# A change to a kernel

A Trainium2 kernel in Tile for eight cores. Each change is traced through the code before it is run; then its result is given, and at the end why.

## The inputs

From the reference program:

~~~python
D_MODEL = 1024
BATCH = 1
SEQ = 128
DEPTH = 2
DEC_BATCH = 1
DEC_SEQ = 256
PAST_LEN = 128
GRID_W = 64
N_EVEN = (DEPTH + 1) // 2
N_ODD = DEPTH // 2
D_CONV = D_MODEL // 2
CONV_W = 3
MLA_HEADS = 8
NOPE_DIM = 64
ROPE_DIM = 32
V_DIM = (D_MODEL // 2) // MLA_HEADS
QK_DIM = NOPE_DIM + ROPE_DIM
Q_RANK = 3 * D_MODEL // 8
KV_RANK = D_MODEL // 4
AX_FREQS = ROPE_DIM // 4
ROPE_BASE = 10000.0
Q_BLOCK = 128
EV_SPLITS = [D_CONV, 2 * D_CONV, 3 * D_CONV, 3 * D_CONV + Q_RANK, 3 * D_CONV + Q_RANK + KV_RANK]
EV_IN = 3 * D_CONV + Q_RANK + KV_RANK + ROPE_DIM
EV_MIX = D_CONV + MLA_HEADS * V_DIM
CHUNK = 128
D_GM = D_MODEL
GM_GROUPS = 8
GM_CH = D_GM // GM_GROUPS
N_EXPERTS = 16
N_GROUPS = 4
EXP_PER_GROUP = N_EXPERTS // N_GROUPS
TOP_K = 2
D_EXPERT = D_MODEL // 4
EPS = 1e-6
kernel_name = "hybrid_flow_prefix_conv_mla_gmlp_moe"
_drawn_inputs = setup_float32
def setup_float32(seed: int = 0) -> dict:
    key = jax.random.key(0)
    ks = iter(jax.random.split(key, 40))
    nrm = lambda shape, sc: jax.random.normal(next(ks), shape, jnp.float32) * sc
    D = D_MODEL
    return {
        "x_prompt": nrm((BATCH, SEQ, D), 1.0),
        "x_sample": nrm((DEC_BATCH, DEC_SEQ, D), 1.0),
        "cache_ckv": nrm((DEC_BATCH, N_EVEN, PAST_LEN, KV_RANK), 1.0),
        "cache_krope": nrm((DEC_BATCH, N_EVEN, PAST_LEN, ROPE_DIM), 1.0),
        "c": nrm((DEC_BATCH, D), 1.0),
        "c_ctx": nrm((D,), 1.0),
        "w_ada": nrm((DEPTH, D, 6 * D), 0.5 * D ** -0.5),
        "b_ada": nrm((DEPTH, 6 * D), 0.02),
        "g_mix": 1.0 + nrm((DEPTH, D), 0.02),
        "g_ffn": 1.0 + nrm((DEPTH, D), 0.02),
        "g_final": 1.0 + nrm((D,), 0.02),
        "ev_w_in": nrm((N_EVEN, D, EV_IN), D ** -0.5),
        "conv_w": nrm((N_EVEN, CONV_W, D_CONV), CONV_W ** -0.5),
        "q_norm_g": 1.0 + nrm((N_EVEN, Q_RANK), 0.02),
        "w_q_up": nrm((N_EVEN, Q_RANK, MLA_HEADS * QK_DIM), Q_RANK ** -0.5),
        "kv_norm_g": 1.0 + nrm((N_EVEN, KV_RANK), 0.02),
        "w_kv_up": nrm((N_EVEN, KV_RANK, MLA_HEADS * (NOPE_DIM + V_DIM)), KV_RANK ** -0.5),
        "ev_w_out": nrm((N_EVEN, EV_MIX, D), EV_MIX ** -0.5),
        "gm_w_in": nrm((N_ODD, D, 2 * D_GM), D ** -0.5),
        "gm_v_g": 1.0 + nrm((N_ODD, D_GM), 0.02),
        "gm_w_s": nrm((N_ODD, GM_GROUPS, CHUNK, CHUNK), CHUNK ** -0.5),
        "gm_b_s": 1.0 + nrm((N_ODD, GM_GROUPS, CHUNK), 0.02),
        "gm_w_out": nrm((N_ODD, D_GM, D), D_GM ** -0.5),
        "router_w": nrm((D, N_EXPERTS), D ** -0.5),
        "router_b": nrm((N_EXPERTS,), 0.01),
        "moe_w1": nrm((DEPTH, N_EXPERTS, D, D_EXPERT), D ** -0.5),
        "moe_w3": nrm((DEPTH, N_EXPERTS, D, D_EXPERT), D ** -0.5),
        "moe_w2": nrm((DEPTH, N_EXPERTS, D_EXPERT, D), D_EXPERT ** -0.5),
    }
def setup_float32(seed=0):
    import zlib
    import numpy as np
    out = dict(_drawn_inputs(seed))
    spreads = {}
    factors = {'cache_krope': 3.249,
     'g_final': 2.916,
     'q_norm_g': 8.0,
     'kv_norm_g': 3.053,
     'gm_v_g': 2.997,
     'gm_b_s': 3.735}
    for name, (base, spread) in spreads.items():
        noise = np.random.default_rng([zlib.crc32(name.encode()), seed]).standard_normal(out[name].shape)
        drawn = base * np.exp(spread * noise) if base else spread * noise
        out[name] = __import__('jax').numpy.asarray(drawn.astype(out[name].dtype))
    for name, factor in factors.items():
        out[name] = (out[name] * factor).astype(out[name].dtype)
    return out
def setup_inputs():
    return {k: jnp.asarray(v).astype(jnp.bfloat16) for k, v in setup_float32(0).items()}
~~~

## The kernel

This version passes the check below. Parts that the changes do not touch are left out, as marked.

~~~python
import numpy as np
from concourse import mybir
import concourse.bass as bass
BF = mybir.dt.bfloat16
F32 = mybir.dt.float32
HF = mybir.dt.float16
AF = mybir.ActivationFunctionType
OP = mybir.AluOpType
X = mybir.AxisListType.X
EPS = 1e-6
SC = 96.0 ** -0.5
C8 = ("core_a", "core_b", "hbm")
def input_shard_spec():
    return {
        "c": (None, C8),
        "c_ctx": (C8,),
        "w_ada": (None, C8, None),
        "conv_w": (None, None, C8),
        "w_kv_up": (None, None, C8),
        "gm_v_g": (None, C8),
        "gm_w_s": (None, C8, None, None),
        "gm_b_s": (None, C8, None),
# ... lines 23 to 41 left out
def kernel(tc, ins, outs):
    nc = tc.nc
    V, S, P, G, SP = nc.vector, nc.scalar, nc.tensor, nc.gpsimd, nc.sync
    groups = [list(range(8))]
    rope_dram = nc.inline_tensor(_rope_table(), name="rope_table")
    tri = np.zeros((48, 64), np.float32)
    for a in range(4):
        for i in range(4):
            for j in range(4):
                tri[:, a * 16 + i * 4 + j] = 1.0 if j < i else 0.0
    tri_dram = nc.inline_tensor(tri, name="tri_table")
    eye_np = np.zeros((128, 192), np.float32)
    eye_np[:, 0:128] = np.eye(128)
    rot = np.zeros((32, 32), np.float32)
    for a in range(2):
        for f in range(8):
            rot[a * 16 + 8 + f, a * 16 + f] = -1.0
            rot[a * 16 + f, a * 16 + 8 + f] = 1.0
    eye_np[64:96, 128:160] = np.eye(32)
    eye_np[96:128, 128:160] = rot
    eye_np[64:96, 160:192] = rot.T
    eye_np[96:128, 160:192] = np.eye(32)
    eye_dram = nc.inline_tensor(eye_np, name="eye_table")
    es = np.zeros((8, 16, 2, 128), np.float32)
    for r in range(8):
        for e in range(2):
            es[r, 2 * r + e, e] = 1.0
    esel_dram = nc.inline_tensor(es.reshape(8, 16, 256), name="expert_rows")
    def dep(inst, on):
        if on is not None:
            tc.add_manual_dep(
                inst.ins, on.ins.name,
                mybir.DependencyInfo(mybir.DependencyClass.Sync, mybir.DependencyReason.DATA),
                reason="order bulk load")
        return inst
    def after(inst, on):
        if on is not None:
            tc.add_manual_dep(
                inst.ins, on.ins.name,
                mybir.DependencyInfo(mybir.DependencyClass.NoSync, mybir.DependencyReason.DATA),
                reason="issue order")
        return inst
    def tables(name, on=None):
        return after(S.preload_act_table_set(name), on)
    with tc.sbuf_pool(name="sb", bufs=1) as sb, tc.sbuf_pool(name="wk", bufs=2) as wk, \
            tc.psum_pool(name="pa", bufs=4) as pa, tc.psum_pool(name="pb", bufs=2) as pb, \
            tc.psum_pool(name="pc", bufs=1) as pcp, \
            tc.manual_schedule(engines={
                mybir.EngineType.SP, mybir.EngineType.Pool, mybir.EngineType.PE,
                mybir.EngineType.DVE, mybir.EngineType.Activation}):
        def T(shape, dt, name, tag=None):
            return sb.tile(shape, dt, name=name, tag=tag or name)
        def PA(dt=F32, shape=(128, 384)):
            return pa.tile(list(shape), dt, tag="pa", name="pat")
        def PB(dt=F32, shape=(128, 384)):
            return pb.tile(list(shape), dt, tag="pb", name="pbt")
        cv = T([128, 2], BF, "cv")
        S.dma_start(out=cv[:, 1:2], in_=ins["c"][0].unsqueeze(1))
        G.dma_start(out=cv[:, 0:1], in_=ins["c_ctx"][:].unsqueeze(1))
        tables("natural_log_exp_and_others")
        eye = T([128, 192], F32, "eye")
        wada = [T([128, 6144], BF, "wada0", "wA"), None]
        for a, b in ((0, 768), (768, 2048)):
            SP.dma_start(out=wada[0][:, a:b], in_=ins["w_ada"][0, :, a:b])
        SP.dma_start(out=eye[:], in_=eye_dram[:])
        xo = T([48, 1024], BF, "xo")
        gid = G.partition_id()
        G.dma_start(out=xo[16:48, :], in_=ins["x_sample"][0, bass.ds(gid * 32, 32), :])
        G.dma_start(out=xo[0:16, :], in_=ins["x_prompt"][0, bass.ds(gid * 16, 16), :])
        vrs = {}
        vrow = {}
        def vload(q, nm, ap, n):
            vrs[nm] = T([n, 128], BF, "vr_" + nm)
            q.dma_start(out=vrs[nm][:], in_=ap)
        br = T([96, 128], BF, "br")
        SP.dma_start(out=br[:], in_=ins["b_ada"].rearrange("l (k p) -> (l k) p", p=128))
        vload(SP, "g_mix", ins["g_mix"].rearrange("l (k p) -> (l k) p", p=128), 16)
        wi = T([128, 8, 672], BF, "wi", "wB")
        def load_win(lo, n, hs_, on=None):
            for h in hs_:
                dep(SP.dma_start(out=wi[:, 4 * h:4 * h + 4, lo:lo + n],
                             in_=ins["ev_w_in"][0, 512 * h:512 * h + 512, 1536 + lo:1536 + lo + n].rearrange("(k p) m -> p k m", p=128)), on if h == hs_[0] else None)
        pid = SP.partition_id()
        load_win(384, 288, (0,))
        ropeo = T([128, 48], F32, "ropeo")
        def rsqrt(out, ssq, n):
            S.activation(out=out, in_=ssq, func=AF.Ln, scale=1.0 / n, bias=epst[0:out.shape[0], :])
            return S.activation(out=out, in_=out, func=AF.Exp, scale=-0.5)
        pay = [32, 48, 32, 16, 64]
        ada_s = [T([128, n], F32, "ada_s%d" % i) for i, n in enumerate(pay)]
        ada_r = [T([128, 8, n], F32, "ada_r%d" % i) for i, n in enumerate(pay)]
        md = [T([128, 48, 2], F32, "md%d" % l) for l in range(2)]
        kvs = T([128, 6, 48], HF, "kvs")
        kvr = T([128, 8, 6, 48], HF, "kvr")
        qs = T([128, 8, 48], F32, "qs")
        qr = T([128, 8, 48], F32, "qr")
        mix = [T([128, 8, 48], HF, "mix%d" % l, "mix") for l in range(2)]
        mixr = [T([128, 8, 48], HF, "mixr%d" % l) for l in range(2)]
        PC = ((0, 2), (2, 4), (4, 8))
        hs = [[T([128, b - a, 48], HF, "hs%d%d" % (i, a)) for a, b in (PC if i else ((0, 4), (4, 8)))] for i in range(4)]
        hall = [[T([128, 8, b - a, 48], HF, "hall%d%d" % (i, a)) for a, b in (PC if i else ((0, 4), (4, 8)))] for i in range(4)]
        def hk(i, k):
            j, (a, b) = [(j, p) for j, p in enumerate(PC) if p[0] <= k < p[1]][0]
            return hall[i][j][:, :, k - a, :]
        def piece(k):
            return [j for j, p in enumerate(PC) if p[0] <= k < p[1]][0]
        cs = [T([16, 48], HF, "cs%d" % l) for l in range(2)]
        crv = [T([16, 8, 48], HF, "crv%d" % l) for l in range(2)]
        YP = ((0, 2), (2, 4), (4, 6), (6, 7), (7, 8))
# ... lines 151 to 153 left out
        FP = ((0, 256), (256, 512), (512, 1024))
        fin_s = [T([48, b - a], BF, "fin_s%d" % a) for a, b in FP]
        fin_r = [T([48, 8, b - a], BF, "fin_r%d" % a) for a, b in FP]
        shared = ada_r + [kvr, qr] + mixr + [t for p in hall for t in p] + crv + [y for l in yr for y in l] + [sq_r] + fin_r
        with tc.collective(replica_groups=groups, shared_outs=[t[:] for t in shared], sems=36) as cc:
            sems = list(cc.sems)
            idh = T([128, 128], HF, "idh")
            ones = T([128, 128], BF, "ones")
            V.memset(ones[:], 1.0)
            sel = T([128, 64], BF, "sel")
            G.tensor_copy(out=sel[64:128, :], in_=eye[64:128, 128:192])
            kv32 = T([128, 3, 48], F32, "kv32")
            G.memset(kv32[0:64, 2, :], 0.0)
            cvp = T([128, 388], F32, "cvp")
            G.memset(cvp[:], 0.0)
            epst = T([128, 1], F32, "epst")
            V.memset(epst[:], EPS)
            def send(out, in_, **kw):
                s = sems.pop(0)
                n = cc.remote_dma_broadcast_einops(out, in_, remote_sem=s, **kw)
                cc.wait_inc(s, n, acquire=[out])
                return cc.last_trigger
            def flat(t):
                return t[:].rearrange("p k c -> p (k c)")
            def r8(ps):
                return ps.rearrange("p (r c) -> p r c", r=8)
            def split(hi, lo, src):
                a = S.copy(out=hi, in_=src)
                return a, V.tensor_tensor(out=lo, in0=src, in1=hi, op=OP.subtract)
            SEG = ((1, slice(16, 48), 32), (0, slice(0, 16), 16))
            zs = T([128, 384], BF, "zs")
            V.memset(zs[:], 0.0)
            def busy(n, ps=None):
                ps = ps or PB()
                for _ in range(n):
                    P.matmul(ps[:], lhsT=zs[:, 0:128], rhs=zs[:], start=True, stop=True)
            warm = pcp.tile([128, 384], F32, tag="pc1", name="warm")
            busy(10, warm)
            ce = T([128, 2], F32, "ce")
            S.activation(out=ce[:], in_=cv[:], func=AF.Exp, scale=-1.0)
# ... lines 194 to 198 left out
            V.tensor_copy(out=cT[:, 0, :], in_=c32[:])
            V.tensor_tensor(out=cT[:, 1, :], in0=c32[:], in1=cT[:, 0, :], op=OP.subtract)
            ident = T([128, 128], BF, "ident")
            V.tensor_copy(out=ident[:], in_=eye[:, 0:128])
            V.tensor_copy(out=idh[:], in_=eye[:, 0:128])
            def ada_mm(w, b0, nb, pm=None):
                pm = pm or PB()
                for m in range(nb):
                    P.matmul(pm[:, 4 * m:4 * m + 4], lhsT=w[:, (b0 + m) * 128:(b0 + m + 1) * 128],
                             rhs=cT[:].rearrange("p a b -> p (a b)"), start=True, stop=True)
                return pm
            def ada_red(i, nb, pm):
                ada.red = V.tensor_reduce(out=ada_s[i][:].rearrange("p (m v) -> p m v", v=2),
                                          in_=pm[:, 0:4 * nb].rearrange("p (m h v) -> p m v h", h=2, v=2), axis=X, op=OP.add)
                return send(ada_r[i][:], ada_s[i][:], repeat="R p f -> S p R f")
            def ada(i, l, b0, nb):
                return ada_red(i, nb, ada_mm(wada[l], b0, nb))
            def ada_sum(i, l, b0, nb, mid=lambda: None):
                m = md[l][:, b0:b0 + nb, :]
                V.tensor_reduce(out=m.rearrange("p m v -> p (m v)"), in_=ada_r[i][:].rearrange("p r f -> p f r"), axis=X, op=OP.add)
                mid()
                V.tensor_tensor(out=m, in0=m, in1=bt[:, l * 48 + b0:l * 48 + b0 + nb].unsqueeze(2).broadcast_to([128, nb, 2]), op=OP.add)
            tr_a0 = ada(0, 0, 0, 16)
            busy(2, warm)
            xown = [T([128, 4, 48], F32, "xown%d" % h, "xA%d" % h) for h in range(2)]
            pxo = []
            for h in range(2):
                ps = PA()
                for k in range(4):
                    P.matmul(ps[:, k * 48:(k + 1) * 48], lhsT=xo[:, (4 * h + k) * 128:(4 * h + k + 1) * 128], rhs=ident[0:48, 0:48],
                             start=True, stop=True)
                pxo.append(ps)
            wkv = T([128, 2, 128], BF, "wkv")
# ... lines 232 to 234 left out
            def rstd_begin():
                return pcp.tile([128, 48], F32, tag="pc0", name="pss_")
            def sq_act(x, n):
                sq_act.n += 1
                sq = T([128, 4, 48], HF, "sqo%d" % sq_act.n, "sqo%d" % (sq_act.n % 3))
                S.activation(out=sq[:, 0:n], in_=x, func=AF.Square)
                return sq
            sq_act.n = 0
            def sq_mm(ps, sq, n0, n, total=8, tok=False):
                for k in range(n):
                    if tok:
                        P.matmul(ps[0:48, 0:1], lhsT=sq[:, k, :], rhs=ones[:, 0:1], start=(n0 + k == 0), stop=(n0 + k == total - 1))
                        continue
                    P.matmul(ps[:], lhsT=ones[:], rhs=sq[:, k, :], start=(n0 + k == 0), stop=(n0 + k == total - 1))
            def rstd_end(ps, n=1024):
                r = wk.tile([128, 48], F32, name="rso")
                rsqrt(r[:], ps[:], n)
                return r
            def tokbc(r, n=8):
                return r[:].unsqueeze(1).broadcast_to([128, n, 48])
            def k4c(ps, n=4):
                return ps.rearrange("p (k c) -> p k c", k=n)
            sqx = [sq_act(k4c(pxo[h][:, 0:192]), 4) for h in range(2)]
            busy(2, warm)
            psx = rstd_begin()
            for h in range(2):
                sq_mm(psx, sqx[h], 4 * h, 4)
            rx = rstd_end(psx)
            load_win(384, 288, (1,), ada.red)
            dep(SP.dma_start(out=ropeo[:], in_=rope_dram[bass.ds(pid, 1)].rearrange("o p c -> (o p) c")), None)
            load_win(0, 384, (0, 1))
            cw = T([3, 64], BF, "cw")
            SP.dma_start(out=cw[:], in_=ins["conv_w"][0])
            ckc = T([128, 256], BF, "ckc")
            SP.dma_start(out=ckc[:], in_=ins["cache_ckv"][0, 0])
            krc = T([128, 64], BF, "krc")
            SP.dma_start(out=krc[:, 0:32], in_=ins["cache_krope"][0, 0])
            wqr = T([128, 3, 768], BF, "wqr", "hid")
            for k in range(3):
                SP.dma_start(out=wqr[:, k], in_=ins["w_q_up"][0, k * 128:(k + 1) * 128, :])
            vt = T([128, 48], F32, "vt")
            bt = T([128, 96], F32, "bt")
            cwt = T([128, 3], F32, "cwt")
            def vmake(nms):
                c0 = vmake.n
                ps = PB()
                for nm in nms:
                    n = vrs[nm].shape[0]
                    vrow[nm] = (vmake.n, vmake.n + n)
                    P.matmul(ps[:, vmake.n:vmake.n + n], lhsT=vrs[nm][:], rhs=ident[0:n, 0:n], start=True, stop=True)
                    vmake.n += n
                V.tensor_copy(out=vt[:, c0:vmake.n], in_=ps[:, c0:vmake.n])
            vmake.n = 0
            def vec(nm, l=0, n=8):
                a, _ = vrow[nm]
                return vt[:, a + l * n:a + (l + 1) * n]
            pvr = PB()
            P.matmul(pvr[:, 128:224], lhsT=br[:], rhs=ident[0:96, 0:96], start=True, stop=True)
            V.tensor_copy(out=bt[:], in_=pvr[:, 128:224])
            vmake(["g_mix"])
            busy(14, warm)
            def gains(l, kind, g, name):
                A = T([128, 8, 2], F32, name)
                V.scalar_tensor_tensor(out=A[:], in0=md[l][:, kind * 8:kind * 8 + 8, :], scalar=1.0,
                                       in1=vec(g, l).unsqueeze(2).broadcast_to([128, 8, 2]), op0=OP.add, op1=OP.mult)
                return A
            def widen(src, name):
                w = T([128, 8, 48], F32, name, name[:2])
                G.tensor_copy(out=w[:, :, 0:16], in_=src[:, :, 0:1].broadcast_to([128, 8, 16]))
                G.tensor_copy(out=w[:, :, 16:48], in_=src[:, :, 1:2].broadcast_to([128, 8, 32]))
                return w
            def mod(l, kind):
                return md[l][:, kind * 8:(kind + 1) * 8, :]
            xr = [T([128, 4, 48], F32, "xr%d" % h, "xa%d" % h) for h in range(2)]
            def xrm(h):
                V.tensor_tensor(out=xr[h][:], in0=k4c(pxo[h][:, 0:192]), in1=tokbc(rx, 4), op=OP.mult)
            ada_sum(0, 0, 0, 16, lambda: xrm(0))
            xrm(1)
            A0 = gains(0, 1, "g_mix", "A0m")
            h0 = [T([128, 4, 48], F32, "h0%d" % h, "h32%d" % h) for h in range(2)]
            h0l = [T([128, 4, 48], HF, "h0l%d" % h) for h in range(2)]
            for o in range(2):
                for j, sl, n in SEG:
                    for h in range(2):
                        kb = slice(4 * h, 4 * h + 4)
                        (V if j else G).tensor_tensor(
                            out=h0[h][:, :, sl], in0=(h0 if o else xr)[h][:, :, sl],
                            in1=(mod(0, 0) if o else A0[:])[:, kb, j:j + 1].broadcast_to([128, 4, n]), op=OP.add if o else OP.mult)
            for h in range(2):
                S.copy(out=hs[0][h][:], in_=h0[h][:])
            for h in range(2):
                hs_c = V.tensor_tensor(out=h0l[h][:], in0=h0[h][:], in1=hs[0][h][:], op=OP.subtract)
            send(hall[0][0][:], hs[0][0][:], repeat="R p k c -> S p R k c")
            for h in range(2):
                S.copy(out=flat(xown[h]), in_=pxo[h][:, 0:192])
            wr = T([128, 8, 64], BF, "wr")
            V.tensor_copy(out=wr[:].rearrange("p k (o f) -> p k o f", o=2), in_=wi[:, :, 640:672].unsqueeze(2).broadcast_to([128, 8, 2, 32]))
            def bulk(dst, src, on=None):
                dep(SP.dma_start(out=dst, in_=src), on)
            wq = T([128, 24, 128], BF, "wq", "w13_1")
            def wq_prep(k, parts=(0, 1)):
                src = wqr[:, k].rearrange("p (h m) -> p h m", h=8)
                dst = wq[:, 8 * k:8 * k + 8]
                if 0 in parts:
                    V.tensor_copy(out=dst[:, :, 0:96], in_=src)
                if 1 in parts:
                    V.tensor_copy(out=dst[:, :, 96:128], in_=src[:, :, 64:96])
            wq_prep(0)
            wq_prep(1)
            def proj2(ps, w, lo, n):
                for j, t in enumerate((hs[0], h0l)):
                    for k in range(8):
                        P.matmul(ps, lhsT=w[:, k, lo:lo + n], rhs=t[k // 4][:, k % 4, :], start=(j == 0 and k == 0), stop=(j == 1 and k == 7))
# ... lines 348 to 352 left out
            proj2(pkr[64:128, 0:48], wr, 0, 64)
            vmake(["kvg", "qg"])
            pskv = rstd_begin()
            sq_mm(pskv, sqk, 0, 2, 2)
# ... lines 357 to 362 left out
            ckT = T([128, 2, 128], HF, "ckT")
            pck = PB()
            for k in range(2):
                P.matmul(pck[:, k * 128:(k + 1) * 128], lhsT=ckc[:, k * 128:(k + 1) * 128], rhs=ident[:], start=True, stop=True)
            wc = T([128, 8, 3, 64], BF, "wc", "wgu")
            def load_wc(i, on):
                bulk(wc[:, :, i, :], ins["ev_w_in"][0, :, bass.ds(pid * 64 + i * 512, 64)].rearrange("(k p) m -> p k m", p=128), on)
            for i in (1, 2):
                load_wc(i, None)
            V.tensor_tensor(out=kv32[64:128, 2, :], in0=pkr[64:128, 0:48], in1=ropeo[64:128, :], op=OP.mult)
            kvg = vec("kvg", 0, 2)
            for j in range(2):
                V.scalar_tensor_tensor(out=kv32[:, j, :], in0=pkv[:, j * 48:(j + 1) * 48], scalar=kvg[:, j:j + 1], in1=rkv[:],
                                       op0=OP.mult, op1=OP.mult)
            S.copy(out=kvs[:, 0:3, :], in_=kv32[:])
            q32 = T([128, 3, 48], F32, "q32")
            V.tensor_tensor(out=q32[:], in0=k4c(pq[:, 0:144], 3),
                            in1=vec("qg", 0, 3).unsqueeze(2).broadcast_to([128, 3, 48]), op=OP.mult)
            wq_prep(2, (0,))
            kv_i = V.tensor_tensor(out=kvs[:, 3:6, :], in0=kv32[:], in1=kvs[:, 0:3, :], op=OP.subtract)
            load_wc(0, kv_i)
            tr_kv = send(kvr[:], kvs[:], repeat="R p f c -> S p R f c")
            qhl = T([128, 2, 3, 48], HF, "qhl")
            split(qhl[:, 0], qhl[:, 1], q32[:])
            wq_prep(2, (1,))
            sqq = sq_act(k4c(pq[:, 0:144], 3), 3)
            S.copy(out=ckT[:].rearrange("p k c -> p (k c)"), in_=pck[:, 0:256])
            kr3 = krc[:].rearrange("p (o a h f) -> p o a h f", o=2, a=2, h=2)
            G.tensor_copy(out=kr3[:, 1, :, 0, :], in_=kr3[:, 0, :, 1, :])
            G.tensor_scalar(out=kr3[:, 1, :, 1, :], in0=kr3[:, 0, :, 0, :], scalar1=-1.0, scalar2=None, op0=OP.mult)
            busy(2)
            pqu = [PA() for _ in range(2)]
            for h in range(8):
# ... lines 396 to 401 left out
            pck2 = pcp.tile([128, 384], F32, tag="pc1", name="pck2")
            P.matmul(pck2[64:128, 0:128], lhsT=krc[:], rhs=ident[:], start=True, stop=True)
            for k in range(2):
                P.matmul(pck2[0:64, 0:128], lhsT=wkv[:, k, 0:64], rhs=ckT[:, k, :], start=(k == 0), stop=(k == 1))
            for k in range(2):
                P.matmul(pck2[:, 128:192], lhsT=ckT[:, k, :], rhs=wkv[:, k, 64:128], start=(k == 0), stop=(k == 1))
            P.matmul(pck2[64:128, 192:195], lhsT=cw[:], rhs=ident[0:3, 0:3], start=True, stop=True)
            rq = rstd_end(psq, 384)
            S.copy(out=kT[:, 0, 384:512], in_=pck2[:, 0:128])
            S.copy(out=vv[:, 3, :], in_=pck2[:, 128:192])
            tq = T([128, 48], F32, "tq")
            V.tensor_tensor(out=tq[:], in0=rq[:], in1=ropeo[:], op=OP.mult)
            for g in range(2):
                qf_i = V.tensor_tensor(out=qs[:, 4 * g:4 * g + 4], in0=k4c(pqu[g][:, 0:192]), in1=tokbc(tq, 4), op=OP.mult)
            V.tensor_tensor(out=kT[:, 1, 384:512], in0=pck2[:, 0:128], in1=kT[:, 0, 384:512], op=OP.subtract)
            V.tensor_copy(out=cwt[64:128, :], in_=pck2[64:128, 192:195])
            send(qr[:], qs[:], rearrange="R p S h -> S p R h")
            send(hall[0][1][:], hs[0][1][:], repeat="R p k c -> S p R k c")
# ... lines 420 to 423 left out
            def load_wo0(lo, hi, on):
                for h in range(lo, hi):
                    cols = slice(h * 256, (h + 1) * 256)
                    for p in range(2):
                        bulk(wo[0][64 - 64 * p:128 - 64 * p, :, cols],
                             ins["ev_w_out"][0, 512 * p:512 * p + 512, cols].rearrange("(k p) m -> p k m", p=64), on)
                        on = None
            load_wo0(0, 2, None)
            for q, nm, ap, n in ((G, "g_ffn", ins["g_ffn"].rearrange("l (k p) -> (l k) p", p=128), 16),
                                 (G, "g_fin", ins["g_final"].rearrange("(k p) -> k p", p=128), 8),
                                 (G, "vg", ins["gm_v_g"][:, :], 1)):
                vload(q, nm, ap, n)
            rw = T([128, 8, 16], BF, "rw")
            rb = T([48, 16], BF, "rb")
            G.dma_start(out=rb[:], in_=ins["router_b"][:].partition_broadcast(48))
            trit = T([48, 64], F32, "trit")
            G.dma_start(out=trit[:], in_=tri_dram[:])
            eself = T([16, 2, 128], F32, "eself", "bt_")
            G.dma_start(out=eself[:], in_=esel_dram[bass.ds(gid, 1)].rearrange("o e (a m) -> (o e) a m", a=2))
            w2 = [None] * 2
            w13t = [[None] * 2 for _ in range(2)]
            def load_moe13(l, e, on, hs_=(0, 1)):
                if hs_[0] == 0:
                    w13t[l][e] = T([128, 2, 8, 256], BF, "w13_%d%d" % (l, e), "w13_%d" % e)
                t = w13t[l][e]
                for h in hs_:
                    rows = slice(512 * h, 512 * h + 512)
                    for j, nm in ((0, "moe_w1"), (1, "moe_w3")):
                        bulk(t[:, j, 4 * h:4 * h + 4], ins[nm][l, e, rows].rearrange("(k p) f -> p k f", p=128), on)
                        on = None
            def load_moe2(l, on):
                w2[l] = T([128, 2, 2, 1024], BF, "w2_%d" % l, "wB")
                for e in range(2):
                    for h in range(2):
                        bulk(w2[l][:, e, h], ins["moe_w2"][l, e, h * 128:(h + 1) * 128, :], on)
                        on = None
            wcf = wc[:].rearrange("p k i c -> p k (i c)")
            def projc(ps, lo, n, ks=range(8)):
                for k in ks:
                    P.matmul(r8(ps[128 - n:128, :]), lhsT=wcf[:, k, lo:lo + n], rhs=hall[0][k // 4][:, :, k % 4, :],
                             start=(k == 0), stop=(k == 7))
            pk = PA()
            n = 0
            for j in range(2):
                for k in range(2):
                    P.matmul(r8(pk[0:64, :]), lhsT=wkv[:, k, 0:64], rhs=kvr[:, :, 3 * j + k, :], start=(n == 0), stop=(n == 3))
                    n += 1
            for j in range(2):
                P.matmul(r8(pk[64:128, :]), lhsT=sel[64:128, :], rhs=kvr[64:128, :, 3 * j + 2, :], start=(j == 0), stop=(j == 1))
            pvT = PB()
            n = 0
            for j in range(2):
                for k in range(2):
                    P.matmul(r8(pvT[0:64, :]), lhsT=wkv[:, k, 64:128], rhs=kvr[:, :, 3 * j + k, :], start=(n == 0), stop=(n == 3))
                    n += 1
            pvi = PA()
            projc(pvi, 64, 128, range(4))
            cg = T([128, 384], F32, "cg", "sgt")
            qT = T([128, 2, 384], HF, "qT")
            qseg = ((slice(128, 384), slice(16, 48)), (slice(0, 128), slice(0, 16)))
            for o, c in qseg:
                S.copy(out=r8(qT[:, 0, o]), in_=qr[:, :, c])
                V.tensor_tensor(out=r8(qT[:, 1, o]), in0=qr[:, :, c], in1=r8(qT[:, 0, o]), op=OP.subtract)
            split(kT[:, 0, 0:384], kT[:, 1, 0:384], pk[:])
            vT = T([64, 384], HF, "vT")
            S.copy(out=r8(vT[:, 0:128]), in_=r8(pvT[0:64, :])[:, :, 0:16])
            S.copy(out=r8(vT[:, 128:384]), in_=r8(pvT[0:64, :])[:, :, 16:48])
            po = pcp.tile([128, 384], F32, tag="pc1", name="po")
            psc = {}
            tiles = (1, 2, 0)
            nks = {0: 128, 1: 384, 2: 384}
            def score(t, pairs, n):
                pss = psc[t]
                for a, b in pairs:
                    ql = qT[:, a, t * 128:(t + 1) * 128]
                    kk = r8(kT[:, b, 0:384])
                    if t == 0:
                        P.matmul(r8(pss[:, 0:128]), lhsT=ql, rhs=kk[:, :, 0:16], start=(n == 0), stop=(n == 2))
                    else:
                        P.matmul(r8(pss[:, 0:256]), lhsT=ql, rhs=kk[:, :, 16:48], start=(n == 0), stop=(n == 2))
                    n += 1
            for t in tiles:
# ... lines 506 to 513 left out
            def sm_a(t, mid=lambda: None):
                nk = nks[t]
                mx = wk.tile([128, 1], F32, name="mx")
                V.tensor_reduce(out=mx[:], in_=psc[t][:, 0:nk], axis=X, op=OP.max)
                mid()
                nm = wk.tile([128, 1], F32, name="nm")
                V.tensor_scalar(out=nm[:], in0=mx[:], scalar1=-SC, scalar2=None, op0=OP.mult)
                pe = T([128, 384], HF, "pe%d" % t)
                sm = T([128, 1], F32, "sm%d" % t)
                S.activation(out=pe[:, 0:nk], in_=psc[t][:, 0:nk], func=AF.Exp, bias=nm[:], scale=SC, accum_out=sm[:])
                st[t] = [pe, sm]
            def sm_b(t):
                nk = nks[t]
                pe, sm = st[t]
                ri = wk.tile([128, 1], F32, name="ri")
                V.reciprocal(out=ri[:], in_=sm[:])
                V.tensor_scalar(out=pe[:, 0:nk], in0=pe[:, 0:nk], scalar1=ri[:], scalar2=None, op0=OP.mult)
                ppt = PB(HF, (128, 384))
                for j in range(nk // 128):
                    P.transpose(ppt[:, j * 128:(j + 1) * 128], pe[:, j * 128:(j + 1) * 128], idh[:])
                pT = T([128, 384], HF, "pT%d" % t)
                S.copy(out=pT[:, 0:nk], in_=ppt[:, 0:nk])
                st[t].append(pT)
            def sm_c(t):
                vt0 = 0 if t == 0 else 1
                nk = nks[t]
                for j in range(nk // 128):
                    P.matmul(po[0:64, t * 128:(t + 1) * 128], lhsT=vv[:, vt0 + j, :], rhs=st[t][2][:, j * 128:(j + 1) * 128],
                             start=(j == 0), stop=(j == nk // 128 - 1))
            cvseg = ((slice(0, 16), 1, 128), (slice(16, 48), 131, 256))
            def conv_in(i):
                sl, o, m = cvseg[i]
                V.tensor_tensor(out=r8(cvp[64:128, o:o + m]), in0=r8(pvi[64:128, :])[:, :, sl], in1=r8(cg[64:128, :])[:, :, sl], op=OP.mult)
            cy = T([128, 386], F32, "cy", "ug")
            pvv = PB(HF, (128, 3, 64))
            for t in range(3):
                P.transpose(pvv[:, t, :], vT[:, t * 128:(t + 1) * 128], idh[0:64, 0:64])
            projc(pvi, 64, 128, range(4, 8))
            sm_a(1)
            sm_a(2)
            S.copy(out=vv[:, 0:3, :], in_=pvv[:])
            sm_a(0)
            S.copy(out=cg[64:128, :], in_=pvi[0:64, :])
            pm1 = ada_mm(wada[0], 16, 24, pcp.tile([128, 384], F32, tag="pc0", name="pm1"))
            sm_b(1)
            sm_b(2)
            ada_red(1, 24, pm1)
            load_wo0(2, 4, ada.red)
            sm_b(0)
            conv_in(0)
            conv_in(1)
            S.activation(out=cy[64:128, :], in_=cvp[64:128, 0:386], func=AF.Copy, scale=cwt[64:128, 0:1])
            for t in (1, 2):
                sm_c(t)
# ... lines 568 to 571 left out
            for i in (1, 2):
                V.scalar_tensor_tensor(out=cy[64:128, :], in0=cvp[64:128, i:i + 386], scalar=cwt[64:128, i:i + 1], in1=cy[64:128, :],
                                       op0=OP.mult, op1=OP.add)
            for sl, o, m in ((slice(0, 16), 0, 128), (slice(16, 48), 130, 256)):
                mix_i = V.tensor_tensor(out=mix[0][64:128, :, sl], in0=r8(pb_[64:128, :])[:, :, sl], in1=r8(cy[64:128, o:o + m]), op=OP.mult)
            for sl, o, m in ((slice(16, 48), 128, 256), (slice(0, 16), 0, 128)):
                S.copy(out=mix[0][0:64, :, sl], in_=r8(po[0:64, o:o + m]))
            send(mixr[0][:], mix[0][:], rearrange="R p S f -> S p R f")
            dep(SP.dma_start(out=rw[:], in_=ins["router_w"].rearrange("(k p) e -> p k e", p=128)), mix_i)
            load_moe13(0, 0, None, (0,))
            wada5 = T([128, 1024], BF, "wada5")
            wada[1] = T([128, 6144], BF, "wada1", "wA")
            wo[1] = T([128, 8, 1024], BF, "wo1", "wo")
            def load_ada1(lo, hi, on):
                for i in range(lo, hi):
                    bulk(wada[1][:, i * 1024:(i + 1) * 1024], ins["w_ada"][1, :, i * 1024:(i + 1) * 1024], on if i == lo else None)
            load_ada1(0, 2, None)
            load_moe13(0, 0, None, (1,))
            ada_sum(1, 0, 16, 24)
            vmake(["g_ffn", "g_fin", "vg"])
            busy(9)
            g2 = widen(mod(0, 2), "g2_0")
            Af = widen(gains(0, 4, "g_ffn", "A0f"), "Af0")
            Bf = widen(mod(0, 3), "Bf0")
            rbf = T([48, 16], F32, "rbf")
            G.tensor_copy(out=rbf[:], in_=rb[:])
            def out_proj(l, xprev, gate, name):
                xn, pso = [], []
# ... lines 600 to 609 left out
                def cut(t, i):
                    return t[i // 2][:, i % 2 * 2:i % 2 * 2 + 2].rearrange("p k c -> p (k c)")
                def mul(i):
                    V.tensor_tensor(out=cut(xn, i), in0=pso[i][:, 0:96], in1=gate[:, 2 * i:2 * i + 2].rearrange("p k c -> p (k c)"), op=OP.mult)
# ... lines 614 to 620 left out
            def scaled(xv, Aw):
                xa = []
                for h in range(2):
                    a = T([128, 4, 48], F32, "xa%d" % h)
                    V.tensor_tensor(out=a[:], in0=xv[h][:], in1=Aw[:, 4 * h:4 * h + 4], op=OP.mult)
                    xa.append(a)
                return xa
            def modulated(xa, pss, Bw, i, want32=False):
                r = rstd_end(pss)
                trs = []
                def part(j):
                    a, b = PC[j]
                    return xa[a // 4][:, a % 4:a % 4 + b - a]
                def mul(j):
                    a, b = PC[j]
                    V.tensor_tensor(out=part(j), in0=part(j), in1=tokbc(r, b - a), op=OP.mult)
# ... lines 637 to 643 left out
                if want32:
                    for h in range(2):
# ... lines 646 to 648 left out
                        for j, (a, b) in enumerate(PC):
                            if a // 4 == h:
                                ks = slice(a % 4, a % 4 + b - a)
                                V.tensor_tensor(out=lo[:, ks], in0=t[:, ks], in1=hs[i][j][:], op=OP.subtract)
                        h32.append(lo)
                return h32, trs
            def router_mm(l, hlo, pr, j):
                for k in range(8):
                    a = PC[piece(k)][0]
                    lhs = hlo[k // 4][:, k % 4, :] if j else hs[1 + 2 * l][piece(k)][:, k - a, :]
                    P.matmul(pr[0:48, 0:16], lhsT=lhs, rhs=rw[:, k, :], start=(j == 0 and k == 0), stop=(j == 1 and k == 7))
            def router(l, pr):
                sg = wk.tile([48, 16], F32, name="sg")
# ... lines 662 to 665 left out
                se = wk.tile([48, 16], F32, name="se")
                V.tensor_tensor(out=se[:], in0=sg[:], in1=rbf[:], op=OP.add)
                s4 = se[:].rearrange("p (g e) -> p g e", e=4)
                pm = wk.tile([48, 4, 2], F32, name="pm")
                s22 = se[:].rearrange("p (g a b) -> p g a b", a=2, b=2)
                V.tensor_tensor(out=pm[:], in0=s22[:, :, :, 0], in1=s22[:, :, :, 1], op=OP.max)
                pa_ = wk.tile([48, 4, 2], F32, name="pa_")
                V.tensor_tensor(out=pa_[:], in0=s22[:, :, :, 0], in1=s22[:, :, :, 1], op=OP.add)
                t1 = wk.tile([48, 4], F32, name="t1")
                V.tensor_tensor(out=t1[:], in0=pm[:, :, 0], in1=pm[:, :, 1], op=OP.add)
                t2 = wk.tile([48, 4], F32, name="t2")
                V.tensor_reduce(out=t2[:], in_=pa_[:], axis=X, op=OP.max)
                gs = wk.tile([48, 4], F32, name="gs")
                V.tensor_tensor(out=gs[:], in0=t1[:], in1=t2[:], op=OP.max)
                def beaten(v, n, name):
# ... lines 681 to 683 left out
                    a = wk.tile(shp, F32, name="bt_a" + name)
                    b = wk.tile(shp, F32, name="bt_b" + name)
                    V.tensor_tensor(out=a[:], in0=vj, in1=vi, op=OP.is_equal)
                    V.tensor_tensor(out=a[:], in0=a[:],
                                    in1=trit[:, 0:n * 16].rearrange("p (n i j) -> p n i j", n=n, i=4), op=OP.mult)
                    V.tensor_tensor(out=b[:], in0=vj, in1=vi, op=OP.is_gt)
                    V.tensor_tensor(out=a[:], in0=a[:], in1=b[:], op=OP.add)
                    r = wk.tile([48, n, 4], F32, name="bt_r" + name)
# ... lines 692 to 695 left out
                gm = wk.tile([48, 4], F32, name="gm")
                V.tensor_scalar(out=gm[:], in0=gr[:, 0, :], scalar1=0.5, scalar2=None, op0=OP.is_lt)
                w = wk.tile([48, 4, 4], F32, name="wsel")
# ... lines 699 to 701 left out
                den = wk.tile([48, 1], F32, name="den")
                V.tensor_reduce(out=den[:], in_=w[:].rearrange("p g e -> p (g e)"), axis=X, op=OP.add)
                V.reciprocal(out=den[:], in_=den[:])
                cw_ = wk.tile([48, 16], HF, name="cw_")
# ... lines 706 to 708 left out
            def moe(l, h32, gate, on_router=lambda i: None, on_end=lambda i: None, at=lambda f: None):
                hid = T([128, 4, 384], HF, "hid%d" % l, "hid")
                pend = []
                def flush():
                    for f, sa in pend:
                        V.tensor_tensor(out=hid[:, f, :], in0=sa[:], in1=pcb[f // 2][:], op=OP.mult)
                    del pend[:]
                pcb = []
                for f in range(4):
                    wt = w13t[l][f // 2]
                    fs = slice(f % 2 * 128, (f % 2 + 1) * 128)
                    p1, p3 = PA(), PA()
                    order = [(p1, 0, k) for k in range(8)] + [(p3, 1, k) for k in range(8)]
                    if f == 0:
                        order.sort(key=lambda o: (piece(o[2]), o[1]))
                    for n, (ps, j, k) in enumerate(order):
                        P.matmul(r8(ps[:]), lhsT=wt[:, j, k, fs], rhs=hk(1 + 2 * l, k), start=(k == 0), stop=(k == 7))
                        if f == 0 and n == 3:
                            pr = PB()
                            router_mm(l, h32, pr, 0)
                        if f == 0 and n == 7:
# ... lines 730 to 733 left out
                        if f == 2 and n == 3:
                            pct = PB(HF, (16, 48))
                            P.transpose(pct[:], cw_[:], idh[0:48, 0:48])
                            cs_i[0] = V.tensor_copy(out=cs[l][:], in_=pct[:])
# ... lines 738 to 745 left out
                    if f == 2:
                        for e in range(2):
                            pe_ = pcp.tile([128, 384], F32, tag="pc%d" % e, name="pcb")
                            P.matmul(pe_[:], lhsT=esel[:, e, :], rhs=crv[l][:].rearrange("e r c -> e (r c)"), start=True, stop=True)
                            pcb.append(pe_)
                    if f >= 2:
# ... lines 752 to 754 left out
                def w2mm(d, js):
                    if d not in pd:
                        pd[d] = PA()
                    for j in js:
                        P.matmul(pd[d][:], lhsT=w2[l][:, j // 2, j % 2, d * 128:(d + 1) * 128], rhs=hid[:, j, :],
                                 start=(j == 0), stop=(j == 3))
# ... lines 761 to 789 left out
            def halves(x):
                hi, lo = [T([128, 8, 48], HF, "xhl%d" % j, ("kT", "qT")[j]) for j in range(2)]
                for h in range(2):
                    ks = slice(4 * h, 4 * h + 4)
                    G.tensor_copy(out=hi[:, ks], in_=x[h][:])
                    G.tensor_tensor(out=lo[:, ks], in0=x[h][:], in1=hi[:, ks], op=OP.subtract)
                return hi, lo
# ... lines 797 to 821 left out
            pm2 = ada_mm(wada[1], 0, 16, pcp.tile([128, 384], F32, tag="pc1", name="pm2"))
# ... lines 823 to 840 left out
            def load_wo1(lo, hi, on):
                for h in range(lo, hi):
                    bulk(wo[1][:, h], ins["gm_w_out"][0, h * 128:(h + 1) * 128, :], on if h == lo else None)
            def loads_router(on):
                bulk(wgv[:], ins["gm_w_in"][0, :, bass.ds(pid * 128 + 1024, 128)].rearrange("(k p) m -> p k m", p=128), on)
                bulk(wgu[:], ins["gm_w_in"][0, :, bass.ds(pid * 128, 128)].rearrange("(k p) m -> p k m", p=128))
                SP.dma_start(out=wsl[:], in_=ins["gm_w_s"][0, 0])
                SP.dma_start(out=bsb[:], in_=ins["gm_b_s"][0, 0].partition_broadcast(128))
                load_ada1(2, 6, None)
            def loads_end(on):
                load_wo1(0, 4, on)
            g5 = {}
            def gate0(f):
                if f == 1:
                    ada_red(3, 8, ada_mm(wada5, 0, 8))
                else:
                    ada_sum(3, 0, 40, 8)
                    g5[0] = widen(mod(0, 5), "g5_0")
                    ada_sum(2, 1, 0, 16)
                    m1["A1m"] = gains(1, 1, "g_mix", "A1m")
                    m1["Am"] = widen(m1["A1m"], "Am1")
                    m1["Bm"] = widen(mod(1, 0), "Bm1")
# ... lines 863 to 865 left out
            def out2(p3, a, b):
                V.tensor_tensor(out=xa2[a // 4][:, a % 4:a % 4 + b - a], in0=p3, in1=m1["Am"][:, a:b], op=OP.mult)
# ... lines 868 to 877 left out
            warm2 = pcp.tile([128, 384], F32, tag="pc1", name="warm2")
# ... lines 879 to 886 left out
            def mmg(ps, w, ks):
                for k in ks:
                    P.matmul(r8(ps[:]), lhsT=w[:, k, :], rhs=hk(2, k), start=(k == 0), stop=(k == 7))
# ... lines 890 to 925 left out
            warm3 = pcp.tile([128, 384], F32, tag="pc1", name="warm3")
# ... lines 927 to 960 left out
            def out4(p3, a, b):
                V.tensor_tensor(out=yf[a // 4][:, a % 4:a % 4 + b - a], in0=p3,
                                in1=vec("g_fin")[:, a:b].unsqueeze(2).broadcast_to([128, b - a, 48]), op=OP.mult)
# ... lines 964 to 980 left out
~~~

## The check

Each version is built for the chip and then run in the instruction-level simulator with its race detector on. The run must end, and the outputs must be finite and agree with the reference within bounds. A version can fail by a data race, a semaphore race, a deadlock, NaN or inf, wrong values, a read of memory that it has not written, or a refusal by the build. The simulator fills memory that was never written with NaN and refuses most reads of bytes that still belong to an earlier tile. Tile gives a tile its slot at its first write; tiles of one tag take their slots in the order in which the code first writes them, while other ready work may be reordered; a deadlock over slots is found when the kernel is built. The race detector takes semaphore waits and drains, with what follows from them, as order. Queue order serves between TensorE's matmuls and transposes, except in the row-tile case below; on another engine it does not order a compute instruction's write after an earlier compute instruction's read, whatever the distance. It also counts as data races, when nothing orders them, two engines on one PSUM bank and 32-partition quadrant, reads included; two matmuls from different row tiles of one tiling mode into one bank and quadrant; and two Pool instructions in which different Q7 cores both read or both write the same 16 partitions, the cores being counted from each operand's start partition. A wait on an engine's compute instruction covers its earlier compute instructions. Most reads of SBUF or PSUM bytes last written under another tensor's name are refused, padding included.

## Change 1, to the kernel above

~~~diff
--- before.py
+++ after.py
@@ -121,8 +121,8 @@
             for h in hs_:
                 dep(SP.dma_start(out=wi[:, 4 * h:4 * h + 4, lo:lo + n],
                              in_=ins["ev_w_in"][0, 512 * h:512 * h + 512, 1536 + lo:1536 + lo + n].rearrange("(k p) m -> p k m", p=128)), on if h == hs_[0] else None)
+        load_win(384, 288, (0, 1))
         pid = SP.partition_id()
-        load_win(384, 288, (0,))
         ropeo = T([128, 48], F32, "ropeo")
         def rsqrt(out, ssq, n):
             S.activation(out=out, in_=ssq, func=AF.Ln, scale=1.0 / n, bias=epst[0:out.shape[0], :])
@@ -131,8 +131,8 @@
         ada_s = [T([128, n], F32, "ada_s%d" % i) for i, n in enumerate(pay)]
         ada_r = [T([128, 8, n], F32, "ada_r%d" % i) for i, n in enumerate(pay)]
         md = [T([128, 48, 2], F32, "md%d" % l) for l in range(2)]
-        kvs = T([128, 6, 48], HF, "kvs")
-        kvr = T([128, 8, 6, 48], HF, "kvr")
+        kvs = T([128, 5, 48], HF, "kvs")
+        kvr = T([128, 8, 5, 48], HF, "kvr")
         qs = T([128, 8, 48], F32, "qs")
         qr = T([128, 8, 48], F32, "qr")
         mix = [T([128, 8, 48], HF, "mix%d" % l, "mix") for l in range(2)]
@@ -162,8 +162,8 @@
             V.memset(ones[:], 1.0)
             sel = T([128, 64], BF, "sel")
             G.tensor_copy(out=sel[64:128, :], in_=eye[64:128, 128:192])
+            G.tensor_copy(out=sel[0:64, :], in_=eye[64:128, 128:192])
             kv32 = T([128, 3, 48], F32, "kv32")
-            G.memset(kv32[0:64, 2, :], 0.0)
             cvp = T([128, 388], F32, "cvp")
             G.memset(cvp[:], 0.0)
             epst = T([128, 1], F32, "epst")
@@ -219,7 +219,26 @@
                 mid()
                 V.tensor_tensor(out=m, in0=m, in1=bt[:, l * 48 + b0:l * 48 + b0 + nb].unsqueeze(2).broadcast_to([128, nb, 2]), op=OP.add)
             tr_a0 = ada(0, 0, 0, 16)
-            busy(2, warm)
+            vt = T([128, 48], F32, "vt")
+            bt = T([128, 96], F32, "bt")
+            cwt = T([128, 3], F32, "cwt")
+            def vmake(nms):
+                c0 = vmake.n
+                ps = PB()
+                for nm in nms:
+                    n = vrs[nm].shape[0]
+                    vrow[nm] = (vmake.n, vmake.n + n)
+                    P.matmul(ps[:, vmake.n:vmake.n + n], lhsT=vrs[nm][:], rhs=ident[0:n, 0:n], start=True, stop=True)
+                    vmake.n += n
+                V.tensor_copy(out=vt[:, c0:vmake.n], in_=ps[:, c0:vmake.n])
+            vmake.n = 0
+            def vec(nm, l=0, n=8):
+                a, _ = vrow[nm]
+                return vt[:, a + l * n:a + (l + 1) * n]
+            pvr = PB()
+            P.matmul(pvr[:, 128:224], lhsT=br[:], rhs=ident[0:96, 0:96], start=True, stop=True)
+            V.tensor_copy(out=bt[:], in_=pvr[:, 128:224])
+            vmake(["g_mix"])
             xown = [T([128, 4, 48], F32, "xown%d" % h, "xA%d" % h) for h in range(2)]
             pxo = []
             for h in range(2):
@@ -260,8 +279,7 @@
             for h in range(2):
                 sq_mm(psx, sqx[h], 4 * h, 4)
             rx = rstd_end(psx)
-            load_win(384, 288, (1,), ada.red)
-            dep(SP.dma_start(out=ropeo[:], in_=rope_dram[bass.ds(pid, 1)].rearrange("o p c -> (o p) c")), None)
+            dep(SP.dma_start(out=ropeo[:], in_=rope_dram[bass.ds(pid, 1)].rearrange("o p c -> (o p) c")), ada.red)
             load_win(0, 384, (0, 1))
             cw = T([3, 64], BF, "cw")
             SP.dma_start(out=cw[:], in_=ins["conv_w"][0])
@@ -272,26 +290,6 @@
             wqr = T([128, 3, 768], BF, "wqr", "hid")
             for k in range(3):
                 SP.dma_start(out=wqr[:, k], in_=ins["w_q_up"][0, k * 128:(k + 1) * 128, :])
-            vt = T([128, 48], F32, "vt")
-            bt = T([128, 96], F32, "bt")
-            cwt = T([128, 3], F32, "cwt")
-            def vmake(nms):
-                c0 = vmake.n
-                ps = PB()
-                for nm in nms:
-                    n = vrs[nm].shape[0]
-                    vrow[nm] = (vmake.n, vmake.n + n)
-                    P.matmul(ps[:, vmake.n:vmake.n + n], lhsT=vrs[nm][:], rhs=ident[0:n, 0:n], start=True, stop=True)
-                    vmake.n += n
-                V.tensor_copy(out=vt[:, c0:vmake.n], in_=ps[:, c0:vmake.n])
-            vmake.n = 0
-            def vec(nm, l=0, n=8):
-                a, _ = vrow[nm]
-                return vt[:, a + l * n:a + (l + 1) * n]
-            pvr = PB()
-            P.matmul(pvr[:, 128:224], lhsT=br[:], rhs=ident[0:96, 0:96], start=True, stop=True)
-            V.tensor_copy(out=bt[:], in_=pvr[:, 128:224])
-            vmake(["g_mix"])
             busy(14, warm)
             def gains(l, kind, g, name):
                 A = T([128, 8, 2], F32, name)
@@ -308,9 +306,10 @@
             xr = [T([128, 4, 48], F32, "xr%d" % h, "xa%d" % h) for h in range(2)]
             def xrm(h):
                 V.tensor_tensor(out=xr[h][:], in0=k4c(pxo[h][:, 0:192]), in1=tokbc(rx, 4), op=OP.mult)
-            ada_sum(0, 0, 0, 16, lambda: xrm(0))
+            ada_sum(0, 0, 0, 16)
+            A0 = gains(0, 1, "g_mix", "A0m")
+            xrm(0)
             xrm(1)
-            A0 = gains(0, 1, "g_mix", "A0m")
             h0 = [T([128, 4, 48], F32, "h0%d" % h, "h32%d" % h) for h in range(2)]
             h0l = [T([128, 4, 48], HF, "h0l%d" % h) for h in range(2)]
             for o in range(2):
@@ -374,12 +373,14 @@
             for j in range(2):
                 V.scalar_tensor_tensor(out=kv32[:, j, :], in0=pkv[:, j * 48:(j + 1) * 48], scalar=kvg[:, j:j + 1], in1=rkv[:],
                                        op0=OP.mult, op1=OP.mult)
-            S.copy(out=kvs[:, 0:3, :], in_=kv32[:])
+            S.copy(out=kvs[64:128, 2, :], in_=kv32[64:128, 2, :])
+            S.copy(out=kvs[:, 0:2, :], in_=kv32[:, 0:2])
             q32 = T([128, 3, 48], F32, "q32")
             V.tensor_tensor(out=q32[:], in0=k4c(pq[:, 0:144], 3),
                             in1=vec("qg", 0, 3).unsqueeze(2).broadcast_to([128, 3, 48]), op=OP.mult)
             wq_prep(2, (0,))
-            kv_i = V.tensor_tensor(out=kvs[:, 3:6, :], in0=kv32[:], in1=kvs[:, 0:3, :], op=OP.subtract)
+            V.tensor_tensor(out=kvs[0:64, 2, :], in0=kv32[64:128, 2, :], in1=kvs[64:128, 2, :], op=OP.subtract)
+            kv_i = V.tensor_tensor(out=kvs[:, 3:5, :], in0=kv32[:, 0:2], in1=kvs[:, 0:2, :], op=OP.subtract)
             load_wc(0, kv_i)
             tr_kv = send(kvr[:], kvs[:], repeat="R p f c -> S p R f c")
             qhl = T([128, 2, 3, 48], HF, "qhl")
@@ -434,12 +435,6 @@
                                  (G, "vg", ins["gm_v_g"][:, :], 1)):
                 vload(q, nm, ap, n)
             rw = T([128, 8, 16], BF, "rw")
-            rb = T([48, 16], BF, "rb")
-            G.dma_start(out=rb[:], in_=ins["router_b"][:].partition_broadcast(48))
-            trit = T([48, 64], F32, "trit")
-            G.dma_start(out=trit[:], in_=tri_dram[:])
-            eself = T([16, 2, 128], F32, "eself", "bt_")
-            G.dma_start(out=eself[:], in_=esel_dram[bass.ds(gid, 1)].rearrange("o e (a m) -> (o e) a m", a=2))
             w2 = [None] * 2
             w13t = [[None] * 2 for _ in range(2)]
             def load_moe13(l, e, on, hs_=(0, 1)):
@@ -469,7 +464,8 @@
                     P.matmul(r8(pk[0:64, :]), lhsT=wkv[:, k, 0:64], rhs=kvr[:, :, 3 * j + k, :], start=(n == 0), stop=(n == 3))
                     n += 1
             for j in range(2):
-                P.matmul(r8(pk[64:128, :]), lhsT=sel[64:128, :], rhs=kvr[64:128, :, 3 * j + 2, :], start=(j == 0), stop=(j == 1))
+                rows = slice(64 - 64 * j, 128 - 64 * j)
+                P.matmul(r8(pk[64:128, :]), lhsT=sel[rows, :], rhs=kvr[rows, :, 2, :], start=(j == 0), stop=(j == 1))
             pvT = PB()
             n = 0
             for j in range(2):
@@ -585,6 +581,12 @@
             def load_ada1(lo, hi, on):
                 for i in range(lo, hi):
                     bulk(wada[1][:, i * 1024:(i + 1) * 1024], ins["w_ada"][1, :, i * 1024:(i + 1) * 1024], on if i == lo else None)
+            rb = T([48, 16], BF, "rb")
+            SP.dma_start(out=rb[:], in_=ins["router_b"][:].partition_broadcast(48))
+            trit = T([48, 64], F32, "trit")
+            SP.dma_start(out=trit[:], in_=tri_dram[:])
+            eself = T([16, 2, 128], F32, "eself", "bt_")
+            SP.dma_start(out=eself[:], in_=esel_dram[bass.ds(pid, 1)].rearrange("o e (a m) -> (o e) a m", a=2))
             load_ada1(0, 2, None)
             load_moe13(0, 0, None, (1,))
             ada_sum(1, 0, 16, 24)
~~~

### Trace

1. The hunks, in diff order.
 - a: `load_win(384, 288, (0, 1))` now precedes `pid`; it writes both halves of `wi`, columns 384 to 671.
 - b: `kvs` and `kvr` go from 6 feature slots to 5.
 - c: a Pool copy fills `sel[0:64, :]`; the memset of `kv32[0:64, 2, :]` is removed.
 - d: `vt`, `bt`, `cwt`, `vmake`, `vec`, the `pvr` matmul and `vmake(["g_mix"])` move up to just after `ada(0, ...)`, replacing `busy(2, warm)`. Tag `pb` is touched.
 - e: `ropeo` now carries the dependency on `ada.red`; the late half-load of `wi` is removed.
 - f: the old place of the block in d is emptied.
 - g: `A0` comes before `xrm(0)` and `xrm(1)`, and the `mid` argument is dropped.
 - h: `kvs` is written by two ACT copies and two DVE subtractions; the low part of slot 2 goes to partitions 0 to 63.
 - i, k: the `rb`, `trit`, `eself` loads move from the Pool queue to the SP queue, later in the code, with `pid` for `gid`.
 - j: the rope part of `pk` contracts rows 64:128, then rows 0:64.

2. Hunks a and e. Does anything read `wi` before its second half arrives? The same columns are still loaded in two DMAs, h=0 and h=1, and the tile's readers (`wr`, `proj2`) come later in the code, so Tile derives their waits. The removed wait on `ada.red` only staggered the second load. `ada.red` is set inside `ada_red`, called by `ada(0, 0, 0, 16)`, before the `ropeo` line uses it. `bass.ds(pid, 1)` still follows `pid`, and `load_win` itself does not use `pid`. No fault here.

3. Hunk b, indices. Slots of `kvs`: hi 0, 1; slot 2 shared; lo 3, 4. Printed readers: `kvr[:, :, 3 * j + k, :]` with j=0 gives 0 and 1, with j=1 gives 3 and 4; all are below 5. The old `3 * j + 2` would give 5 at j=1, out of range, but that line is replaced by index 2. `send(kvr[:], kvs[:], repeat="R p f c -> S p R f c")` takes f=5 on both sides. The shapes agree.

4. Hunk c, `sel`. Are the two Pool copies a core conflict? Both inputs are `eye[64:128, 128:192]`, starting at 64, so counted from the start partition the same cores read the same partitions. The outputs are disjoint, 64:128 and 0:64. Values: rows 0:64 of `sel` equal rows 64:128, which is what a low part stored 64 partitions lower needs. `eye` is loaded by SP earlier, and both halves of `sel` are written before use.

5. The removed memset. Who reads `kv32[0:64, 2, :]`? The printed readers are now `kv32[64:128, 2, :]` and `kv32[:, 0:2]`. Slot 2 rows 64:128 are written by the multiply with `ropeo`; slots 0 and 1 by the j loop. The old full `kv32[:]` reads are both gone. Lines 357 to 362 are left out and come before those writes. No NaN source is visible.

6. Hunk h, coverage. `kvs[64:128, 2]` by ACT, `kvs[0:2]` by ACT, `kvs[0:64, 2]` by DVE, `kvs[3:5]` by DVE: 5 slots by 128 partitions, complete before the send. The DVE subtraction has inputs `kv32[64:128, ...]` and `kvs[64:128, ...]`, both starting in quadrant 2, so the two-quadrant hang condition on Vector inputs does not apply; the output starting at partition 0 is a legal start. The ACT write of slot 2 and the DVE read of it are a tracked dependency. Values: hi + lo of the rope rows, as before.

7. Hunks d and f. Does the move starve tag `pb` (2 slots)? `ada_mm` takes one, `pvr` another, `vmake` the third. Its first write waits for `ada_red`'s reduce, which DVE issues before the `bt` copy; no later instruction is needed for that release. The chain ends. `br` and `vrs["g_mix"]` are SP loads issued before; `ident` is defined above. `vt` is written to column 16 here; later `vmake` calls continue from `vmake.n`. `ada_sum` uses `bt` only when called. The removed `busy` wrote only `warm`, a value nobody needs here.

8. Hunk g. `gains(0, 1, ...)` reads `md[0]` slots 8 to 15 and `vec("g_mix", 0)`, both written by then. `xrm` depends on `rx` and `pxo` only. `ada_sum`'s default `mid` does nothing. Reordering is harmless.

9. Hunks i and k. `rbf` copies `rb` after the new DMA; `trit` is read in `router`, further down. `eself` has tag `bt_`; its printed write precedes every `moe` call. Lines left out may hold other users of that tag, and then their order cannot be judged. HWDGE serves plain loads, no cast is involved (`rb` is BF from bf16 inputs, the tables are F32), so SP may issue them.

10. Hunk j. The lines:
 `rows = slice(64 - 64 * j, 128 - 64 * j)`
 `P.matmul(r8(pk[64:128, :]), lhsT=sel[rows, :], rhs=kvr[rows, :, 2, :], start=(j == 0), stop=(j == 1))`
 Trip j=0: rows 64:128, K=64, output partitions 64:128. Trip j=1: rows 0:64, K=64, the same output partitions, 384 fp32 columns in the same bank. The arithmetic is right: hi at 64:128 plus lo at 0:64, and `start` at j=0 clears only quadrants 2 and 3, sparing the finished `pk[0:64]`.

11. Do the two trips use different row tiles? The Trainium skill states that the tile's row comes from where `lhsT` and `rhs` start in SBUF and its column from where the output starts in PSUM. Trip 0 starts at 64, trip 1 at 0; both are 64 rows by 64 columns, one tiling mode, at (64, 64) and (0, 64). The old code used rows 64:128 in both trips, so one row tile.

12. Is there any order between the trips beyond the queue? They are adjacent TensorE instructions. Trip 1's operands come from Pool (`sel`) and the remote receive (`kvr`), so any wait it carries is on those, not on trip 0's completion. No reader of `pk` lies between them: `split(kT..., pk[:])` comes later. Tile gives two TensorE instructions on one bank queue order only, and the skill's PSUM page says different row tiles must not access one bank at the same time and that software must keep them apart; colliding writes from different row tiles into one bank and quadrant raise an error at 4 or more columns. Here there are 384 columns in quadrants 2 and 3. The check counts precisely this pair as a data race.

13. Could the earlier `pk[0:64]` matmuls matter? They are K=128 into quadrants 0 and 1, which are other quadrants. `pvT` is in another pool's bank. They neither add a conflict nor separate the two trips.

14. Weighing. Every other hunk closes on printed lines, apart from possible unseen users of tag `bt_`. The accumulating pair into `pk[64:128]` changes row tile between its two matmuls with nothing but queue order between them, and this holds on every schedule, since manual scheduling issues them back to back. The forecast is a data race on the PSUM bank of `pk`, reported at the j=1 matmul.

Verdict before the run: it fails with a data race (chance of passing: 5 in 100).

### Result

The version failed with a data race.

~~~text
concourse.bass_interp.WorkerRaceCondition: Worker process crashed during simulation: 5 (exit code 1), 7 (exit code 1)
Worker 5 raised bass_rust.PsumBankConflict: PSUM bank conflict (core 4): PE WRITE(pat_601) and the earlier PE WRITE(pat_601) both use PSUM bank 2, partitions 64-95, and nothing orders them: the earlier instruction is PE instruction #452 and engine PE is only synchronized with PE instructions through #324. PSUM collision: two Tensor Engine matmuls from different row tiles (stationary operands at SBUF partitions 64 and 0, tiling mode 64x64) write the same PSUM bank quadrant (partitions 64-127 and 64-127) without ordering. The PE array runs different row tiles of one tiling mode concurrently; on  [cut]
Prior Instruction I-606 :  PE Matmult out=[dt.float32@pat_601_set+24576:[[384, 64], [1, 384]]] in=[dt.float16@kvr_148_set+122976:[[1920, 64], [240, 8], [1, 48]], dt.bfloat16@sel_205_set+4096:[[64, 64], [1, 64]]] start_tensor_calc=True stop_tensor_calc=False tile_size=(64, 64) tile_position=(64, 64) ldweights=False  layer=timed_kernel
Current Instruction I-607 :  PE Matmult out=[dt.float32@pat_601_set+24576:[[384, 64], [1, 384]]] in=[dt.float16@kvr_148_set+96:[[1920, 64], [240, 8], [1, 48]], dt.bfloat16@sel_205_set:[[64, 64], [1, 64]]] start_tensor_calc=False stop_tensor_calc=True tile_size=(64, 64) tile_position=(0, 64) ldweights=False  update:S[PE_88]+=6 layer=timed_kernel
Prior Instruction Traceback:
File "kernel.py", line 468, in kernel
P.matmul(r8(pk[64:128, :]), lhsT=sel[rows, :], rhs=kvr[rows, :, 2, :], start=(j == 0), stop=(j == 1))
Current Instruction Traceback:
File "kernel.py", line 468, in kernel_k
~~~

## Trying a fix

Steps 11 and 12 found it: I-606 (`j=0`, operands at 64, tile (64, 64)) and I-607 (`j=1`, operands at 0, tile (0, 64)) write bank 2, partitions 64-127, unordered. One 128-row matmul sums both parts within one row tile, keeping the five-slot payload.

~~~diff
--- before.py
+++ after.py
@@ -464,7 +464,5 @@
                     P.matmul(r8(pk[0:64, :]), lhsT=wkv[:, k, 0:64], rhs=kvr[:, :, 3 * j + k, :], start=(n == 0), stop=(n == 3))
                     n += 1
-            for j in range(2):
-                rows = slice(64 - 64 * j, 128 - 64 * j)
-                P.matmul(r8(pk[64:128, :]), lhsT=sel[rows, :], rhs=kvr[rows, :, 2, :], start=(j == 0), stop=(j == 1))
+            P.matmul(r8(pk[64:128, :]), lhsT=sel[:], rhs=kvr[:, :, 2, :], start=True, stop=True)
             pvT = PB()
             n = 0
~~~

All 128 rows of `sel` and of slot 2 of `kvr` are written, so one contraction gives high plus low part, and no second write into partitions 64-127 remains. Its row tile starts at 0, as for the matmuls into `pk[0:64]`, and `start=True` spares their quadrants. No tile or semaphore is added. The remaining risk is a fault hidden behind this one, most likely the later `eself` load under tag `bt_`, which may have other users in lines left out. Chance of passing: 88 in 100.

The patched version passed the check.

The run confirms that a single 128-row matmul removes the race and that no second fault stood behind it in the simulator; the patched version was not run on a chip. The patch cures the fault. It drops the split of the contraction into two trips and keeps the rest of the change, the five-slot `kvs` and `kvr` included. The worry about tag `bt_` rested on left-out lines and did not come true; no run tested the other hunks alone.

## Why change 1 failed

The deciding rule stands in the message and on the Trainium skill's PSUM page: different row tiles may not access one bank at the same time, and software must keep them apart. Before the change both trips read rows 64:128 of `sel` and `kvr`, a single row tile, where queue order suffices. The fault is not one of the simulator alone, since that page reports the collision as measured on trn2.

The trace in hindsight. The forecast was right, and steps 11 and 12 decided it. Step 7's count of tag `pb` holds: `busy(10, warm)` passes `warm` and takes no tile of it, and with two slots the third tile waits for the reduce in `ada_red`. Step 9's open point, the order of tag `bt_`, rested on left-out lines; the patched version keeps those loads and passes, so it is settled for the simulator, as are steps 4 and 6.

To carry over. When matmuls into one PSUM bank and quadrant take operands that start at different SBUF partitions, compute each matmul's row tile; two row tiles of one tiling mode may not write one PSUM bank and quadrant with only TensorE queue order between them, whether or not the matmuls belong to one accumulation.
